# A change to a kernel

A Trainium2 kernel in raw Bass. Each change is traced through the code before it is run; then its result is given, and at the end why.

## The inputs

From the reference program:

~~~python
D_MODEL = 1024
BATCH = 1
SEQ = 256
DEPTH = 2
EPS = 1e-6
D_MIX = D_MODEL
LRU_WIDTH = D_MIX // 2
LRU_BLOCKS = 8
LRU_BLOCK_W = LRU_WIDTH // LRU_BLOCKS
LRU_C = 8.0
CONV_W = 4
N_HEADS = 8
QK_NOPE = 64
QK_ROPE = 32
V_HEAD = 64
Q_LORA = 256
KV_LORA = 128
ROPE_THETA = 10000.0
Q_BLOCK = 128
IN_SPLITS = (LRU_WIDTH, 2 * LRU_WIDTH, 2 * LRU_WIDTH + Q_LORA,
             2 * LRU_WIDTH + Q_LORA + KV_LORA)
IN_COLS = 2 * LRU_WIDTH + Q_LORA + KV_LORA + QK_ROPE
D_FF_DENSE = 2816
N_EXPERTS = 8
TOP_K = 2
D_FF_EXPERT = 1792
N_DENSE = (DEPTH + 1) // 2
N_MOE = DEPTH // 2
kernel_name = "hymba_rglru_mla_moe_trunk"
_drawn_inputs = setup_inputs
def setup_inputs(seed: int = 0) -> dict:
    key = jax.random.key(seed)
    ks = jax.random.split(key, 32)
    f32 = jnp.float32
    def nrm(k, shape, fan_in):
        return jax.random.normal(k, shape, f32) * (fan_in ** -0.5)
    def gain(k, shape):
        return 1.0 + 0.02 * jax.random.normal(k, shape, f32)
    def bias(k, shape):
        return 0.02 * jax.random.normal(k, shape, f32)
    u = jax.random.uniform(ks[10], (DEPTH, LRU_WIDTH), f32, minval=0.9, maxval=0.999)
    a0 = u ** (1.0 / LRU_C)
    lru_lambda = jnp.log(a0) - jnp.log1p(-a0)
    return {
        "x": jax.random.normal(ks[0], (BATCH, SEQ, D_MODEL), f32),
        "positions": jnp.broadcast_to(jnp.arange(SEQ, dtype=jnp.int32), (BATCH, SEQ)),
        "norm_mix": gain(ks[1], (DEPTH, D_MODEL)),
        "w_in": nrm(ks[2], (DEPTH, D_MODEL, IN_COLS), D_MODEL),
        "conv_w": nrm(ks[3], (DEPTH, CONV_W, LRU_WIDTH), CONV_W),
        "conv_b": bias(ks[4], (DEPTH, LRU_WIDTH)),
        "lru_wa": nrm(ks[5], (DEPTH, LRU_BLOCKS, LRU_BLOCK_W, LRU_BLOCK_W), LRU_BLOCK_W),
        "lru_ba": bias(ks[6], (DEPTH, LRU_BLOCKS, LRU_BLOCK_W)),
        "lru_wx": nrm(ks[7], (DEPTH, LRU_BLOCKS, LRU_BLOCK_W, LRU_BLOCK_W), LRU_BLOCK_W),
        "lru_bx": bias(ks[8], (DEPTH, LRU_BLOCKS, LRU_BLOCK_W)),
        "lru_lambda": lru_lambda,
        "q_norm": gain(ks[11], (DEPTH, Q_LORA)),
        "w_uq": nrm(ks[12], (DEPTH, Q_LORA, N_HEADS * (QK_NOPE + QK_ROPE)), Q_LORA),
        "kv_norm": gain(ks[13], (DEPTH, KV_LORA)),
        "w_ukv": nrm(ks[14], (DEPTH, KV_LORA, N_HEADS * (QK_NOPE + V_HEAD)), KV_LORA),
        "w_out": nrm(ks[15], (DEPTH, D_MIX, D_MODEL), D_MIX),
        "norm_ffn": gain(ks[16], (DEPTH, D_MODEL)),
        "dense_w_gate": nrm(ks[17], (N_DENSE, D_MODEL, D_FF_DENSE), D_MODEL),
        "dense_w_up": nrm(ks[18], (N_DENSE, D_MODEL, D_FF_DENSE), D_MODEL),
        "dense_w_down": nrm(ks[19], (N_DENSE, D_FF_DENSE, D_MODEL), D_FF_DENSE),
        "router_w": nrm(ks[20], (N_MOE, D_MODEL, N_EXPERTS), D_MODEL),
        "expert_w_gate": nrm(ks[21], (N_MOE, N_EXPERTS, D_MODEL, D_FF_EXPERT), D_MODEL),
        "expert_w_up": nrm(ks[22], (N_MOE, N_EXPERTS, D_MODEL, D_FF_EXPERT), D_MODEL),
        "expert_w_down": nrm(ks[23], (N_MOE, N_EXPERTS, D_FF_EXPERT, D_MODEL), D_FF_EXPERT),
        "norm_final": gain(ks[24], (D_MODEL,)),
    }
def setup_inputs(seed=0):
    import zlib
    import numpy as np
    out = dict(_drawn_inputs(seed))
    spreads = {}
    factors = {'lru_ba': 21.452, 'lru_bx': 8.0, 'q_norm': 5.045, 'kv_norm': 3.364, 'norm_final': 8.116}
    for name, (base, spread) in spreads.items():
        noise = np.random.default_rng([zlib.crc32(name.encode()), seed]).standard_normal(out[name].shape)
        drawn = base * np.exp(spread * noise) if base else spread * noise
        out[name] = __import__('jax').numpy.asarray(drawn.astype(out[name].dtype))
    for name, factor in factors.items():
        out[name] = (out[name] * factor).astype(out[name].dtype)
    return out
~~~

## The kernel

This version passes the check below. Parts that the changes do not touch are left out, as marked.

~~~python
import math
from contextlib import ExitStack
import numpy as np
import concourse.bass as bass
from concourse import mybir
P = 128
F32, F32R, I32, U32 = mybir.dt.float32, mybir.dt.float32r, mybir.dt.int32, mybir.dt.uint32
ALU = mybir.AluOpType
ACT = mybir.ActivationFunctionType
AX = mybir.AxisListType.X
EPS = 1e-6
CONV_W = 4
# ... lines 13 to 15 left out
HALF = QK_ROPE // 2
ROPE_THETA = 10000.0
TOP_K = 2
# ... lines 19 to 21 left out
CHUNK = 2048
FW = 256
MASKED = -1e30
def trunk(nc, x, positions, norm_mix, w_in, conv_w, conv_b, lru_wa, lru_ba, lru_wx, lru_bx,
          lru_lambda, q_norm, w_uq, kv_norm, w_ukv, w_out, norm_ffn, dense_w_gate, dense_w_up,
          dense_w_down, router_w, expert_w_gate, expert_w_up, expert_w_down, norm_final, out):
    DEPTH, D, IN_COLS = w_in.shape
    SEQ = x.shape[1]
    NB = SEQ // P
    KT = D // P
    LW = conv_w.shape[2]
    LT = LW // P
    QL, KVL = w_uq.shape[1], w_ukv.shape[1]
    CT = (QL + KVL) // P
    ZT = IN_COLS - 2 * LW
    E = expert_w_gate.shape[1]
# ... lines 38 to 43 stand in the diff
        order = []
        for s in range(units + 2):
            if s < units:
                order += [("gu", s, 0), ("gu", s, 1)]
# ... lines 48 to 50 left out
    DENSE_ORDER = ffn_order(DENSE_UNITS)
    EXPERT_ORDER = ffn_order(UNITS)
    FIRST = {("mix", 0): 0, ("dense", 0): MIX_CHUNKS,
             ("mix", 1): MIX_CHUNKS + len(DENSE_ORDER)}
    EXPERT0 = FIRST["mix", 1] + MIX_CHUNKS
    PER_JOB = len(EXPERT_ORDER)
    assert PER_JOB % RAW == 0 and PER_JOB % SPLIT == 0
    DENSE_U = DENSE_UNITS * NB
    SLOTS = 3
    ctx = ExitStack()
    with ctx:
        def sb(name, shape, dt=F32):
            return ctx.enter_context(nc.sbuf_tensor(name, shape, dt))
        def sem(name):
            return ctx.enter_context(nc.semaphore(name))
        raw = sb("raw", [P, RAW, CHUNK])
        w_hi = sb("w_hi", [P, SPLIT, CHUNK], F32R)
        w_lo = sb("w_lo", [P, SPLIT, CHUNK], F32R)
        xs = sb("xs", [P, NB, D])
        xn = sb("xn", [P, NB, D])
        act_hi = sb("act_hi", [P, KT, SEQ], F32R)
        act_lo = sb("act_lo", [P, KT, SEQ], F32R)
        sm_hi = sb("sm_hi", [P, SLOTS, NB, FW], F32R)
# ... lines 74 to 83 stand in the diff
        ts = sb("ts", [P, LT, SEQ])
        kcat = sb("kcat", [P, NB, N_HEADS, QK])
        vv = sb("vv", [P, NB, N_HEADS, V_HEAD])
        cn = tr[:, 0:CT, :].rearrange("p t n -> p (t n)").rearrange("p (b n) -> p b n", b=NB)
        qcat = xn[:, :, 0:N_HEADS * QK].rearrange("p b (h d) -> p b h d", h=N_HEADS)
        qkT = sb("qkT", [QK, 2, 2 * SEQ])
        pr = sb("pr", [P, 2, 3 * P])
        pT = sb("pT", [P, 2, 3 * P])
        rope_a = ts[:, 0, :].rearrange("p (h d) -> p h d", h=N_HEADS)
# ... lines 93 to 98 stand in the diff
        prm = sb("prm", [P, 102])
        lru_c = sb("lru_c", [P, 3, DEPTH * LT])
        pos_i = sb("pos_i", [P, NB], I32)
# ... lines 102 to 104 left out
        turn = yg[:, 1, 0:2 * NB * HALF].rearrange("p (w b n) -> p w b n", w=2, b=NB)
# ... lines 106 to 115 left out
        nmx = sb("nmx", [P, 2, 2])
        rs = sb("rs", [P, 2, 2])
        ri = sb("ri", [P, 2, 2])
# ... lines 119 to 143 stand in the diff
        landed = [sem(f"landed{i}") for i in range(RAW)]
        hi_made, lo_made = sem("hi_made"), sem("lo_made")
        used = sem("used")
        x_in, rows_in, pos_in, rw_in, wout_s = sem("x_in"), sem("rows_in"), sem("pos_in"), sem("rw_in"), sem("stored")
        bd_in, grow_in = sem("bd_in"), sem("grow_in")
        bd_zero, consts = sem("bd_zero"), sem("consts")
        prm_t, prm_r = sem("prm_t"), sem("prm_r")
        lam_e, lru_r = sem("lam_e"), sem("lru_r")
        angle_r, trig_r = sem("angle_r"), sem("trig_r")
        ss_r, rstd_r, xn_a, xn_v = sem("ss_r"), sem("rstd_r"), sem("xn_a"), sem("xn_v")
        nT, nT_hi, nT_lo = sem("nT"), sem("nT_hi"), sem("nT_lo")
        xl_r, yg_r = sem("xl_r"), sem("yg_r")
        zss_r, zrstd_r, cn_r, kr_r, kr_c = sem("zss_r"), sem("zrstd_r"), sem("cn_r"), sem("kr_r"), sem("kr_c")
        cT, cT_hi, cT_lo = sem("cT"), sem("cT_hi"), sem("cT_lo")
        q_c, q_r, k_a, k_v = sem("q_c"), sem("q_r"), sem("k_a"), sem("k_v")
        xc_r, gate_p, gate_t = sem("xc_r"), sem("gate_p"), sem("gate_t")
        sq_r, gin_r, gth_r, gg_r, iw_r = sem("sq_r"), sem("gin_r"), sem("gth_r"), sem("gg_r"), sem("iw_r")
        lru_o, lru_hi, lru_lo = sem("lru_o"), sem("lru_hi"), sem("lru_lo")
        qkT_p, qkT_r, s_p, s_r, p_r, pn_r, pT_p, pT_r, o_p, o_hi, o_lo = (
            sem("qkT_p"), sem("qkT_r"), sem("s_p"), sem("s_r"), sem("p_r"), sem("pn_r"), sem("pT_p"),
            sem("pT_r"), sem("o_p"), sem("o_hi"), sem("o_lo"))
        mix_r = sem("mix_r")
        gu_p, sg_r, hid_r, hT_p, hT_hi, hT_lo = (
            sem("gu_p"), sem("sg_r"), sem("hid_r"), sem("hT_p"), sem("hT_hi"), sem("hT_lo"))
        y_r = sem("y_r")
# ... lines 169 to 178 stand in the diff
            n = [0]
            def step(*ins):
                n[0] += 1
                ins[-1].then_inc(s, 1)
                eng.wait_ge(s, n[0])
# ... lines 184 to 190 left out
        def nth(first, c, i=0):
            return first + c + i * PER_JOB
# ... lines 193 to 203 left out
        def load_ffn(eng, order, first, gate, up, down, i=0):
            g, u = by_tile(gate), by_tile(up)
            d = down.rearrange("(s p j) n -> s p (j n)", p=P, j=2)
            for c, (kind, s, k) in enumerate(order):
                r = raw[:, raw_slot(first, c), :]
                eng.wait_ge(lo_made, nth(first, c, i) - RAW + 1)
# ... lines 210 to 212 left out
                        eng.dma_start(dst[:, :, w, :], src[:, 4 * k:4 * k + 4, s * FW:(s + 1) * FW]
                                      ).then_inc(landed[raw_slot(first, c)], 16)
                else:
# ... lines 216 to 224 stand in the diff
                if s >= 2:
                    chunk(c)
                    c += 1
                if s + 1 < units:
                    chunk(c)
                    c += 1
                if s >= 1:
                    turned(s - 1)
                if s + 1 < units:
# ... lines 234 to 239 stand in the diff
                    if b < nb - 1:
                        act.wait_ge(gu_p, s + 1)
                    else:
                        act.wait_ge(used, gu_done(s))
                    o = b if nb == 2 else s % 2
                    act.activation(sg[:, o, :], bank[4 + o][:, 0:FW], ACT.Silu).then_inc(sg_r, 1)
            def turned(s):
                for b in range(nb):
                    act.wait_ge(hT_p, u0 + nb * s + b + 1)
                    o = b if nb == 2 else s % 2
                    act.activation(sm_hi[:, s % SLOTS, b, :], bank[6 + o][:, 0:FW], ACT.Copy).then_inc(hT_hi, 1)
            return finish, turned
        def vec_unit_ops(dve, nb, u0):
            def finish(s):
                for b in range(nb):
                    dve.wait_ge(sg_r, u0 + nb * s + b + 1)
                    o = b if nb == 2 else s % 2
                    dve.tensor_tensor(hid[:, o, :], sg[:, o, :], bank[4 + o][:, FW:2 * FW], ALU.mult).then_inc(hid_r, 1)
            def turned(s):
                for b in range(nb):
                    dve.wait_ge(hT_hi, u0 + nb * s + b + 1)
                    o = b if nb == 2 else s % 2
                    dve.tensor_tensor(sm_lo[:, s % SLOTS, b, :], bank[6 + o][:, 0:FW],
                                      sm_hi[:, s % SLOTS, b, :].bitcast(F32), ALU.subtract).then_inc(hT_lo, 1)
            return finish, turned
        block = ctx.enter_context(nc.Block())
        @block.sync
        def _(sp):
# ... lines 268 to 283 left out
            def load_mix(l):
                first = FIRST["mix", l]
                for c, (wd, k, src) in enumerate(mix_sources(l)):
# ... lines 287 to 290 left out
                    for j in range(2):
                        ks, ns = ((slice(j * k // 2, (j + 1) * k // 2), slice(0, wd)) if k > 1 else
                                  (slice(0, 1), slice(j * wd // 2, (j + 1) * wd // 2)))
                        sp.dma_start(dst[:, ks, ns], src[:, ks, ns]).then_inc(landed[s], 16)
# ... lines 295 to 299 left out
            sp.wait_ge(bd_zero, 1)
            load_gates(0)
            load_mix(0)
            sp.wait_ge(gate_p, 1)
# ... lines 304 to 306 left out
            def job(i, e):
                load_ffn(sp, EXPERT_ORDER, EXPERT0, *(w[0, bass.ds(e, 1)].rearrange("o a b -> (o a) b")
                                                      for w in (expert_w_gate, expert_w_up, expert_w_down)), i=i)
# ... lines 310 to 318 stand in the diff
                sp.wait_ge(out_r, b + 1)
                sp.dma_start(out[0, b * P:(b + 1) * P, :], xn[:, b, :]).then_inc(wout_s, 16)
            sp.wait_ge(wout_s, 16 * NB)
        @block.gpsimd
        def _(pool):
# ... lines 324 to 330 left out
            pool.affine_select(out=ident[:], in_=ident[:], compare_op=ALU.not_equal, fill=1.0, base=0,
                               pattern=[[-1, P]], channel_multiplier=1)
# ... lines 333 to 336 left out
            pool.iota(i8[:], pattern=[[1, E]], base=0, channel_multiplier=0,
                      allow_small_or_imprecise_dtypes=True).then_inc(consts, 1)
# ... lines 339 to 342 left out
            for l in range(DEPTH):
# ... lines 344 to 359 left out
                pool.tensor_tensor(gg[:], gg[:], yg[:], ALU.mult).then_inc(gg_r, 1)
# ... lines 361 to 365 left out
            pool.wait_ge(lru_o, DEPTH)
            pool.dma_start(rw.rearrange("p (k e) -> p k e", k=KT), router_w[0].rearrange("(k p) e -> p k e", p=P)).then_inc(rw_in, 16)
            pool.dma_start(grow, norm_ffn[1].partition_broadcast(P)).then_inc(grow_in, 16)
            step(pool.memset(before, 1.0))
# ... lines 370 to 379 stand in the diff
        def _(act):
            step = stepper(act, a_ch)
            def hi(first, c, width=CHUNK, i=0):
                act.wait_ge(landed[raw_slot(first, c)], 32 * raw_turn(first, c, i))
                if isinstance(i, int) and i == 0 and first + c < SPLIT:
                    pass
                else:
                    act.wait_ge(used, nth(first, c, i) - SPLIT + 1)
                act.activation(w_hi[:, split_slot(first, c), 0:width], raw[:, raw_slot(first, c), 0:width],
                               ACT.Copy).then_inc(hi_made, 1)
# ... lines 390 to 395 left out
            def norm_split(k, gain0):
                for j in range(4):
                    act.wait_ge(nT, 4 * k + j + 1)
                    for t in range(2):
                        kt = 2 * j + t
                        ins = act.activation(act_hi[:, kt, :], bank[4 * (k % 2) + j][:, t * SEQ:(t + 1) * SEQ], ACT.Copy,
                                             scale=prm[:, gain0 + kt:gain0 + kt + 1])
# ... lines 403 to 410 left out
            for l in range(DEPTH):
# ... lines 412 to 458 left out
                for t in range(LT):
# ... lines 460 to 462 left out
                    ins = act.activation(tb[:, t, :], bank[4 + t // 2][:, (t % 2) * SEQ:(t % 2 + 1) * SEQ], ACT.Tanh,
                                         scale=0.5, bias=lru_c[:, 2, c:c + 1])
# ... lines 465 to 511 left out
                act.activation(act_hi[:, 0:LT, :], ts[:], ACT.Copy).then_inc(lru_hi, 1)
# ... lines 513 to 517 left out
                if l == 0:
                    f0 = FIRST["dense", 0]
# ... lines 520 to 555 stand in the diff
            step = stepper(dve, v_ch)
            def lo(first, c, width=CHUNK, i=0):
                s = split_slot(first, c)
                dve.wait_ge(hi_made, nth(first, c, i) + 1)
                dve.tensor_tensor(w_lo[:, s, 0:width], raw[:, raw_slot(first, c), 0:width],
                                  w_hi[:, s, 0:width].bitcast(F32), ALU.subtract).then_inc(lo_made, 1)
            def norm(k):
                dve.wait_ge(rstd_r, k + 1)
                dve.tensor_scalar(xn[:, 1, :], xs[:, 1, :], rstd[:, 1:2], None, ALU.mult).then_inc(xn_v, 1)
            def norm_split(k, gain0):
                for j in range(4):
                    dve.wait_ge(nT_hi, 4 * k + j + 1)
                    for t in range(2):
                        kt = 2 * j + t
# ... lines 570 to 612 left out
            for l in range(DEPTH):
# ... lines 614 to 728 left out
                dve.tensor_tensor(act_lo[:, 0:LT, :], ts[:], act_hi[:, 0:LT, :].bitcast(F32), ALU.subtract).then_inc(lru_lo, 1)
# ... lines 730 to 738 left out
                if l == 0:
                    f0 = FIRST["dense", 0]
# ... lines 741 to 747 stand in the diff
                            ins = dve.tensor_tensor(xs[:, b, 512 * j:512 * j + 512], xs[:, b, 512 * j:512 * j + 512], bank[2 * b + j][:], ALU.add)
                    ins.then_inc(y_r, 1)
# ... lines 750 to 755 stand in the diff
                ins = dve.max(top[:, b, :], lg[:, b, :])
            step(ins)
            dve.tensor_tensor(dif[:].unsqueeze(2), top[:, :, 0:1], top[:, :, 1:2], ALU.subtract).then_inc(lg_r, 1)
# ... lines 759 to 762 left out
            for b in range(NB):
                for k in range(TOP_K):
# ... lines 765 to 832 stand in the diff
            dve.wait_ge(xn_a, 2 * DEPTH + 1)
            for b in range(NB):
                dve.tensor_tensor(xn[:, b, :], xn[:, b, :], grow, ALU.mult).then_inc(out_r, 1)
        @block.tensor
        def _(pe):
            def chunk(first, c, i=0):
                pe.wait_ge(lo_made, nth(first, c, i) + 1)
                return split_slot(first, c)
# ... lines 841 to 844 left out
            def ffn_products(nb, units, order, first, u0, i):
                y0 = 0 if nb == 2 else 2
                def gate_up(s):
                    for b in range(nb):
                        if nb == 2 and s:
                            pe.wait_ge(hid_r, u0 + nb * (s - 1) + b + 1)
                        if nb == 1 and s != 1:
                            pe.wait_ge(hid_r, u0 + max(s - 1, 0))
                    for k in range(2):
                        c = order.index(("gu", s, k))
                        sl = chunk(first, c, i)
                        for b in range(nb):
                            o = bank[4 + (b if nb == 2 else s % 2)]
                            m = slice(b * P, (b + 1) * P)
                            for kk in range(4):
                                kt = 4 * k + kk
                                n = slice(kk * 2 * FW, (kk + 1) * 2 * FW)
                                ins = three(o[:], act_hi[:, kt, m], act_lo[:, kt, m], w_hi[:, sl, n], w_lo[:, sl, n],
                                            start=(kt == 0), stop=(kt == KT - 1))
                            if b == nb - 1:
                                ins.then_inc(used, 1)
                            elif k == 1:
                                ins.then_inc(gu_p, 1)
                def turn(s):
                    for b in range(nb):
                        u = u0 + nb * s + b
                        o = b if nb == 2 else s % 2
                        pe.wait_ge(hid_r, u + 1)
                        if nb == 2 and s:
                            pe.wait_ge(hT_lo, u - nb + 1)
                        if nb == 1 and s != 1:
                            pe.wait_ge(hT_lo, u0 + max(s - 1, 0))
                        h = hid[:, o, :].rearrange("p (n j) -> p j n", j=2)
                        for j in range(2):
                            ins = pe.transpose(bank[6 + o][:, j * P:(j + 1) * P], h[:, j, :], ident[:])
                        ins.then_inc(hT_p, 1)
                def down(s):
                    sl = chunk(first, order.index(("down", s, 0)), i)
                    for b in range(nb):
                        pe.wait_ge(hT_lo, u0 + nb * s + b + 1)
                        for j in range(2):
                            m = slice(j * P, (j + 1) * P)
                            for n in range(2):
                                w = slice(j * D + 512 * n, j * D + 512 * (n + 1))
                                ins = three(bank[y0 + 2 * b + n][:], sm_hi[:, s % SLOTS, b, m], sm_lo[:, s % SLOTS, b, m],
# ... lines 890 to 902 stand in the diff
                for kt in range(KT):
                    for b in range(NB):
                        c = (kt % 2) * SEQ + b * P
# ... lines 906 to 908 left out
            pe.wait_ge(consts, 1)
            pe.wait_ge(rows_in, 16 * 9)
            pe.transpose(bank[0][:, 0:102], rows, ident[0:102, 0:102]).then_inc(prm_t, 1)
            pe.wait_ge(prm_r, 1)
            for l in range(DEPTH):
# ... lines 914 to 916 left out
                for w in range(2):
                    for k in range(2):
# ... lines 919 to 922 left out
                        for kk in range(4):
                            kt = 4 * k + kk
# ... lines 925 to 930 left out
                for k in range(2):
# ... lines 932 to 934 left out
                    for kk in range(4):
                        kt = 4 * k + kk
# ... lines 937 to 1028 left out
                for c in range(4):
# ... lines 1030 to 1032 left out
                    for kk in range(2):
                        kt = 2 * c + kk
                        for b in range(NB):
                            for j in range(2):
                                m, n = slice(b * P, (b + 1) * P), slice(kk * D + 512 * j, kk * D + 512 * (j + 1))
                                ins = three(bank[2 * b + j][:], act_hi[:, kt, m], act_lo[:, kt, m], w_hi[:, s, n], w_lo[:, s, n],
                                            start=(kt == 0), stop=(kt == KT - 1))
                    ins.then_inc(used, 1)
# ... lines 1041 to 1047 stand in the diff
                for kt in range(KT):
                    ins = three(bank[0][:, b * E:(b + 1) * E], act_hi[:, kt, m], act_lo[:, kt, m], rw_hi[:, kt * E:(kt + 1) * E], rw_lo[:, kt * E:(kt + 1) * E],
                                start=(kt == 0), stop=(kt == KT - 1))
            ins.then_inc(lg_p, 1)
            pe.wait_ge(pick_r, 1)
            pe.wait_ge(consts, 2)
            pe.matmul(bank[1][:, 0:E], before, pick[:, 0, :], start=True, stop=True)
            pe.matmul(bank[1][:, E:2 * E], before, pick[:, 1, :], start=True, stop=False)
            pe.matmul(bank[1][:, E:2 * E], ones, pick[:, 0, :], start=False, stop=True)
# ... lines 1057 to 1089 stand in the diff
        'norm_final']
def kernel(**inputs):
    import concourse.bacc as _bacc
# ... lines 1093 to 1102 left out
~~~

## The check

Each version is built for the chip and then run in the instruction-level simulator with its race detector on. The run must end, and the outputs must be finite and agree with the reference within bounds. A version can fail by a data race, a semaphore race, a deadlock, NaN or inf, wrong values, a read of memory that it has not written, or a refusal by the build. The simulator fills memory that was never written with NaN and refuses most reads of bytes that still belong to an earlier tile.

## Change 1, to the kernel above

~~~diff
--- before.py
+++ after.py
@@ -38,6 +38,8 @@
     DENSE_UNITS = dense_w_gate.shape[2] // FW
     UNITS = expert_w_gate.shape[3] // FW
     SCALE = 1.0 / math.sqrt(QK)
+    MORE = (NB * P * TOP_K) // (P + 1)
+    JOBS = E + MORE
     assert NB == 2 and DEPTH == 2 and KT == 8 and LT == 4 and UNITS == 7 and SEQ == 256
     MIX_CHUNKS = 12
     def ffn_order(units):
@@ -74,10 +76,11 @@
         sm_lo = sb("sm_lo", [P, SLOTS, NB, FW], F32R)
         c_hi = sm_hi[:, :, 0, :]
         c_lo = sm_lo[:, :, 0, :]
-        xl = sb("xl", [P, LT, CONV_W - 1 + SEQ])
         xc = sb("xc", [P, LT, SEQ])
         yg = sb("yg", [P, LT, SEQ])
         gg = sb("gg", [P, LT, SEQ])
+        mixer_base = nc.sbuf_base
+        xl = sb("xl", [P, LT, CONV_W - 1 + SEQ])
         ta = sb("ta", [P, LT, SEQ])
         tb = sb("tb", [P, LT, SEQ])
         tr = sb("tr", [P, LT, SEQ])
@@ -93,6 +96,7 @@
         rope_b = ts[:, 1, :].rearrange("p (h d) -> p h d", h=N_HEADS)
         kr = sb("kr", [P, NB, QK_ROPE])
         gate_bd = sb("gate_bd", [P, 2, LT, P])
+        mixer_end = nc.sbuf_base
         ident = sb("ident", [P, P])
         mask = sb("mask", [P, 3 * P])
         rows = yg[0:102, 3, 0:P]
@@ -119,25 +123,34 @@
         grow = xc[:, :, :].rearrange("p t n -> p (t n)")
         sg = yg[:, 0:2, :]
         hid = yg[:, 2:4, :]
-        ysb = tr[:, :, :].rearrange("p t n -> p (t n)")
-        sel_s = ta[:, 0, :].rearrange("p (b n) -> p b n", b=NB)
-        sel_g = ta[:, 1, :].rearrange("p (b n) -> p b n", b=NB)
-        sel_t = ta[:, 2, :].rearrange("p (b n) -> p b n", b=NB)
+        expert_at = [mixer_base]
+        def over(name, shape, dt=F32R):
+            at = (expert_at[0] + 31) // 32 * 32
+            expert_at[0] = at + 4 * int(np.prod(shape[1:]))
+            assert expert_at[0] <= mixer_end
+            return nc.alloc_sbuf_tensor_at(name, shape, dt, offset=at)
+        xg_hi, xg_lo = over("xg_hi", [P, NB, D]), over("xg_lo", [P, NB, D])
+        y_hi, y_lo = over("y_hi", [P, D]), over("y_lo", [P, D])
+        sel = over("sel", [P, NB, P])
+        sel_t = over("sel_t", [P, NB, P])
+        xgain = over("xgain", [P, NB, D], F32)
+        wide = over("wide", [P, 2, MORE, NB, E], F32)
+        cur = over("cur", [P, 2, NB], F32)
+        ygate = over("ygate", [P, 1], F32)
         before = gg[:, 0, 0:P]
         ones = gg[:, 0, P:2 * P]
         slot = gg[:, 1, 0:P]
-        slot2 = gg[:, 1, P:2 * P]
         rw = gg[:, 3, 0:KT * E]
         rw_hi, rw_lo = (w[:, 0, 1, 0:KT * E] for w in (sm_hi, sm_lo))
         lg, top, topi, topf = (gg[:, 2, 16 * k:16 * k + 16].rearrange("p (b e) -> p b e", b=NB) for k in range(4))
         topi = topi.bitcast(U32)
         oh = gg[:, 2, 64:64 + 2 * NB * E].rearrange("p (k b e) -> p k b e", k=2, b=NB)
-        pick, gates, place = (gg[:, 3, 64 + 16 * k:80 + 16 * k].rearrange("p (b e) -> p b e", b=NB) for k in range(3))
+        pick = gg[:, 3, 64:80].rearrange("p (b e) -> p b e", b=NB)
+        gates, place = (gg[:, 3, 80 + NB * JOBS * k:80 + NB * JOBS * (k + 1)].rearrange("p (b e) -> p b e", b=NB) for k in range(2))
         i8 = sb("i8", [P, E])
         dif = sb("dif", [P, NB])
         tw = sb("tw", [P, 2, NB])
-        cur = sb("cur", [P, 2, NB])
-        jb = gg[0:1, 3, 128:128 + 4 * E].rearrange("p (k e) -> p k e", k=4)
+        jb = gg[:, 3, 160:160 + 8 * E].rearrange("p (k e) -> p k e", k=8)
         jf = sb("jf", [1, 4])
         jobs = sb("jobs", [1, 4], I32)
         bank = [ctx.enter_context(nc.psum_tensor(f"bank{i}", [P, 512], F32)) for i in range(8)]
@@ -169,10 +182,9 @@
         rw_h, rw_r, lg_p, lg_r, tw_r, pick_r, place_p, jobs_r, xg_r = (
             sem("rw_h"), sem("rw_r"), sem("lg_p"), sem("lg_r"), sem("tw_r"), sem("pick_r"),
             sem("place_p"), sem("jobs_r"), sem("xg_r"))
-        cur_r = sem("cur_r")
-        sel_r, xg_p, xg_hi, xg_lo, sT_p, sT_r, ye_r, sc_p, sc_r = (
-            sem("sel_r"), sem("xg_p"), sem("xg_hi"), sem("xg_lo"), sem("sT_p"), sem("sT_r"),
-            sem("ye_r"), sem("sc_p"), sem("sc_r"))
+        sel_r, xT_p, xT_hi, xT_lo, sT_p, sT_r, yg_hi, yg_lo, sc_p, sc_r, xg_h, xg_l, cur_r = (
+            sem("sel_r"), sem("xT_p"), sem("xT_hi"), sem("xT_lo"), sem("sT_p"), sem("sT_r"),
+            sem("yg_hi"), sem("yg_lo"), sem("sc_p"), sem("sc_r"), sem("xg_h"), sem("xg_l"), sem("cur_r"))
         out_r = sem("out_r")
         a_ch, v_ch, g_ch = sem("scalar_step"), sem("vector_step"), sem("pool_step")
         def stepper(eng, s):
@@ -216,9 +228,9 @@
                     for j in range(2):
                         h = slice(j * CHUNK // 2, (j + 1) * CHUNK // 2)
                         eng.dma_start(r[:, h], d[s][:, h]).then_inc(landed[raw_slot(first, c)], 16)
-        def ffn(ops, units, chunk, ahead):
+        def ffn(ops, units, chunk):
             finish, turned = ops
-            c = ahead
+            c = 2
             for s in range(units + 1):
                 if s >= 1:
                     finish(s - 1)
@@ -234,6 +246,37 @@
                     chunk(c)
                     c += 1
             chunk(c)
+        def job_start(ops, chunk, outputs, scattered):
+            finish, turned = ops
+            chunk(1)
+            outputs()
+            chunk(2)
+            chunk(3)
+            finish(0)
+            chunk(4)
+            chunk(5)
+            turned(0)
+            finish(1)
+            chunk(6)
+            scattered()
+        def job_rest(ops, chunk, matrix, gathered, next_chunk):
+            finish, turned = ops
+            chunk(7)
+            turned(1)
+            chunk(8)
+            for s in range(3, UNITS):
+                finish(s - 1)
+                chunk(3 * s)
+                chunk(3 * s + 1)
+                turned(s - 1)
+                if s == UNITS - 1:
+                    finish(s)
+                if s == 4:
+                    matrix()
+                chunk(3 * s + 2)
+            next_chunk()
+            turned(UNITS - 1)
+            gathered()
         def act_unit_ops(act, nb, u0, gu_done):
             def finish(s):
                 for b in range(nb):
@@ -310,9 +353,9 @@
             with sp.Fori(0, E) as i:
                 job(i, i)
             sp.wait_ge(jobs_r, 1)
-            more = sp.value_load(jobs[0:1, 0:1], min_val=0, max_val=3)
-            with sp.If(more > 0):
-                with sp.Fori(E, E + more) as i:
+            last = sp.value_load(jobs[0:1, 0:1], min_val=E - 1, max_val=E - 1 + MORE)
+            with sp.If(last > E - 1):
+                with sp.Fori(E, last + 1) as i:
                     e = sp.value_load(jobs[0:1, bass.ds(i - (E - 1), 1)], min_val=0, max_val=E - 1)
                     job(i, e)
             for b in range(NB):
@@ -370,10 +413,14 @@
             pool.affine_select(out=before, in_=before, compare_op=ALU.is_gt, fill=0.0, base=0,
                                pattern=[[1, P]], channel_multiplier=-1)
             pool.memset(ones, 1.0)
-            pool.iota(slot, pattern=[[1, P]], base=0, channel_multiplier=0, allow_small_or_imprecise_dtypes=True)
-            pool.iota(slot2, pattern=[[1, P]], base=P, channel_multiplier=0,
+            pool.iota(slot, pattern=[[1, P]], base=0, channel_multiplier=0,
                       allow_small_or_imprecise_dtypes=True).then_inc(consts, 1)
-            pool.wait_ge(xg_r, 1)
+            pool.wait_ge(xn_a, 2 * DEPTH)
+            pool.wait_ge(xn_v, 2 * DEPTH)
+            pool.wait_ge(grow_in, 16)
+            step(pool.tensor_tensor(xgain[:, 0, :], xn[:, 0, :], grow, ALU.mult))
+            step(pool.tensor_tensor(xgain[:, 1, :], xn[:, 1, :], grow, ALU.mult))
+            pool.nop().then_inc(xg_r, 1)
             pool.dma_start(grow, norm_final.partition_broadcast(P)).then_inc(grow_in, 16)
             rms(2 * DEPTH)
         @block.scalar
@@ -520,36 +567,53 @@
                     hi(f0, 0)
                     hi(f0, 1)
                     norm_split(1, 16)
-                    ffn(act_unit_ops(act, NB, 0, lambda s: nth(f0, DENSE_ORDER.index(("gu", s, 1))) + 1), DENSE_UNITS, lambda c: hi(f0, c), 2)
+                    ffn(act_unit_ops(act, NB, 0, lambda s: nth(f0, DENSE_ORDER.index(("gu", s, 1))) + 1), DENSE_UNITS, lambda c: hi(f0, c))
                 else:
                     act.wait_ge(rw_in, 16)
                     act.activation(rw_hi, rw, ACT.Copy).then_inc(rw_h, 1)
                     norm_split(3, 24)
+                    hi(EXPERT0, 0)
+                    hi(EXPERT0, 1)
+                    hi(EXPERT0, 2)
                     act.wait_ge(lg_r, 1)
                     act.activation(tw[:, 0, :], dif[:], ACT.Tanh, scale=0.5).then_inc(tw_r, 1)
-            def job(i):
-                hi(EXPERT0, 0, i=i)
-                hi(EXPERT0, 1, i=i)
-                act.wait_ge(xg_p, i + 1)
-                for j in range(2):
-                    ins = act.activation(act_hi[:, 4 * j:4 * j + 4, 0:P],
-                                         bank[j][:].rearrange("p (k n) -> p k n", k=4), ACT.Copy)
-                ins.then_inc(xg_hi, 1)
-                act.wait_ge(sT_p, i + 1)
-                act.activation(sel_t, bank[7][:, 0:NB * P].rearrange("p (b n) -> p b n", b=NB), ACT.Copy).then_inc(sT_r, 1)
-                ffn(act_unit_ops(act, 1, DENSE_U + UNITS * i, lambda s: nth(EXPERT0, EXPERT_ORDER.index(("gu", s, 1)), i) + 1), UNITS, lambda c: hi(EXPERT0, c, i=i), 2)
+                    act.wait_ge(xg_r, 1)
+                    act.activation(xg_hi[:], xgain[:], ACT.Copy).then_inc(xg_h, 1)
+            def unit_ops(j):
+                return act_unit_ops(act, 1, DENSE_U + UNITS * j,
+                                    lambda s: nth(EXPERT0, EXPERT_ORDER.index(("gu", s, 1)), j) + 1)
+            def gathered(j):
+                act.wait_ge(xT_p, j + 1)
+                for k in range(2):
+                    ins = act.activation(act_hi[:, 4 * k:4 * k + 4, 0:P],
+                                         bank[k][:].rearrange("p (k n) -> p k n", k=4), ACT.Copy)
+                ins.then_inc(xT_hi, 1)
+            def outputs(i):
                 act.wait_ge(used, nth(EXPERT0, PER_JOB, i))
-                for j in range(2):
-                    ins = act.activation(ysb[:, 512 * j:512 * j + 512], bank[2 + j][:], ACT.Copy)
-                ins.then_inc(ye_r, 1)
-            with act.Fori(0, E) as i:
-                job(i)
+                for k in range(2):
+                    ins = act.activation(y_hi[:, 512 * k:512 * k + 512], bank[2 + k][:], ACT.Copy, scale=ygate[:, 0:1])
+                ins.then_inc(yg_hi, 1)
+            def matrix(j):
+                act.wait_ge(sT_p, j + 1)
+                act.wait_ge(sc_p, j)
+                act.activation(ygate[:], bank[6][:, 2 * P:2 * P + 1], ACT.Copy)
+                act.activation(sel_t[:], bank[7][:, NB * P:2 * NB * P].rearrange("p (b n) -> p b n", b=NB),
+                               ACT.Copy).then_inc(sT_r, 1)
+            def job(i, more):
+                job_rest(unit_ops(i), lambda c: hi(EXPERT0, c, i=i), lambda: None,
+                         lambda: gathered(i + 1) if more else None,
+                         lambda: hi(EXPERT0, 0, i=i + 1) if more else None)
+                if more:
+                    job_start(unit_ops(i + 1), lambda c: hi(EXPERT0, c, i=i + 1), lambda: outputs(i), lambda: matrix(i + 1))
+            gathered(0)
+            job_start(unit_ops(0), lambda c: hi(EXPERT0, c) if c > 2 else None, lambda: None, lambda: matrix(0))
             act.wait_ge(jobs_r, 1)
-            more = act.value_load(jobs[0:1, 0:1], min_val=0, max_val=3)
-            with act.If(more > 0):
-                with act.Fori(E, E + more) as i:
-                    job(i)
-            act.wait_ge(sc_r, (E + more) * 4)
+            last = act.value_load(jobs[0:1, 0:1], min_val=E - 1, max_val=E - 1 + MORE)
+            with act.Fori(0, last) as i:
+                job(i, True)
+            job(last, False)
+            outputs(last)
+            act.wait_ge(sc_r, last + 1)
             norm(2 * DEPTH)
         @block.vector
         def _(dve):
@@ -741,7 +805,7 @@
                     lo(f0, 0)
                     lo(f0, 1)
                     norm_split(1, 16)
-                    ffn(vec_unit_ops(dve, NB, 0), DENSE_UNITS, lambda c: lo(f0, c), 2)
+                    ffn(vec_unit_ops(dve, NB, 0), DENSE_UNITS, lambda c: lo(f0, c))
                     dve.wait_ge(used, FIRST["mix", 1])
                     for b in range(NB):
                         for j in range(2):
@@ -750,6 +814,7 @@
             dve.wait_ge(rw_h, 1)
             dve.tensor_tensor(rw_lo, rw, rw_hi.bitcast(F32), ALU.subtract).then_inc(rw_r, 1)
             norm_split(3, 24)
+            lo(EXPERT0, 0)
             dve.wait_ge(lg_p, 1)
             step(dve.tensor_copy(lg, bank[0][:, 0:NB * E].rearrange("p (b e) -> p b e", b=NB)))
             for b in range(NB):
@@ -765,68 +830,97 @@
                     ins = dve.tensor_scalar(oh[:, k, b, :], i8[:], topf[:, b, k:k + 1], None, ALU.is_equal)
             step(ins)
             dve.tensor_tensor(pick, oh[:, 0], oh[:, 1], ALU.add).then_inc(pick_r, 1)
+            lo(EXPERT0, 2)
             dve.wait_ge(tw_r, 1)
             dve.tensor_scalar(tw[:, 1, :], tw[:, 0, :], -0.5, 0.5, ALU.mult, ALU.add).then_inc(tw_r, 1)
             dve.wait_ge(tw_r, 2)
             step(dve.tensor_scalar(tw[:, 0, :], tw[:, 0, :], 0.5, 0.5, ALU.mult, ALU.add))
             for b in range(NB):
-                ins = dve.tensor_scalar(gates[:, b, :], oh[:, 0, b, :], tw[:, 0, b:b + 1], None, ALU.mult)
+                ins = dve.tensor_scalar(gates[:, b, 0:E], oh[:, 0, b, :], tw[:, 0, b:b + 1], None, ALU.mult)
             step(ins)
             for b in range(NB):
-                ins = dve.scalar_tensor_tensor(out=gates[:, b, :], in0=oh[:, 1, b, :], scalar=tw[:, 1, b:b + 1], in1=gates[:, b, :],
+                ins = dve.scalar_tensor_tensor(out=gates[:, b, 0:E], in0=oh[:, 1, b, :], scalar=tw[:, 1, b:b + 1], in1=gates[:, b, 0:E],
                                                op0=ALU.mult, op1=ALU.add)
             step(ins)
+            lo(EXPERT0, 1)
             dve.wait_ge(place_p, 1)
-            step(dve.scalar_tensor_tensor(out=place, in0=bank[1][:, 0:NB * E].rearrange("p (b e) -> p b e", b=NB), scalar=1.0,
-                                          in1=pick, op0=ALU.add, op1=ALU.mult))
-            step(dve.tensor_scalar(place, place, -1.0, None, ALU.add))
-            over, upto, idx, hit = (jb[:, k, :] for k in range(4))
-            step(dve.tensor_scalar(over, bank[1][0:1, NB * E:(NB + 1) * E], P + 0.5, None, ALU.is_gt))
+            step(dve.scalar_tensor_tensor(out=place[:, :, 0:E], in0=bank[1][:, 0:NB * E].rearrange("p (b e) -> p b e", b=NB),
+                                          scalar=1.0, in1=pick, op0=ALU.add, op1=ALU.mult))
+            step(dve.tensor_scalar(place[:, :, 0:E], place[:, :, 0:E], -1.0, None, ALU.add))
+            def matrix(j):
+                if not isinstance(j, int):
+                    dve.wait_ge(sT_p, j)
+                for b in range(NB):
+                    dve.tensor_copy(cur[:, 0, b:b + 1], place[:, b, bass.ds(j, 1)])
+                    ins = dve.tensor_copy(cur[:, 1, b:b + 1], gates[:, b, bass.ds(j, 1)])
+                ins.then_inc(cur_r, 1)
+                dve.wait_ge(cur_r, j + 1)
+                for b in range(NB):
+                    ins = dve.tensor_scalar(sel[:, b, :], slot, cur[:, 0, b:b + 1], None, ALU.is_equal)
+                ins.then_inc(sel_r, 1)
+            dve.wait_ge(consts, 2)
+            matrix(0)
+            dve.wait_ge(xg_h, 1)
+            dve.tensor_tensor(xg_lo[:], xgain[:], xg_hi[:].bitcast(F32), ALU.subtract).then_inc(xg_l, 1)
+            over, upto = (jb[:, k, :] for k in range(2))
+            hit = [jb[:, 2 + j, :] for j in range(MORE)]
+            step(dve.tensor_scalar(over, bank[1][:, NB * E:(NB + 1) * E], P + 0.5, None, ALU.is_gt))
             step(dve.tensor_tensor_scan(upto, over, over, 0.0, ALU.add, ALU.max))
-            step(dve.memset(jf[:], 0.0))
-            step(dve.tensor_copy(jf[:, 0:1], upto[:, E - 1:E]))
-            for j in range(3):
-                step(dve.tensor_scalar(idx, upto, float(j + 1), None, ALU.is_equal))
-                step(dve.tensor_tensor(idx, idx, over, ALU.mult))
-                step(dve.tensor_tensor(hit, idx, i8[0:1, :], ALU.mult))
-                step(dve.tensor_reduce(jf[:, j + 1:j + 2], hit, AX, ALU.add))
+            for j in range(MORE):
+                ins = dve.scalar_tensor_tensor(out=hit[j], in0=upto, scalar=float(j + 1), in1=over, op0=ALU.is_equal, op1=ALU.mult)
+            step(ins)
+            dve.tensor_scalar(jf[:, 0:1], upto[0:1, E - 1:E], float(E - 1), None, ALU.add)
+            for j in range(MORE):
+                ins = dve.tensor_tensor(jb[0:1, 5 + j, :], hit[j][0:1], i8[0:1, :], ALU.mult)
+            step(ins)
+            step(dve.tensor_reduce(jf[:, 1:1 + MORE], jb[0:1, 5:5 + MORE, :], AX, ALU.add))
             dve.tensor_copy(jobs[:], jf[:]).then_inc(jobs_r, 1)
-            dve.wait_ge(grow_in, 16)
-            for b in range(NB):
-                ins = dve.tensor_tensor(xn[:, b, :], xn[:, b, :], grow, ALU.mult)
-            ins.then_inc(xg_r, 1)
-            def job(i, e, slots):
-                for b in range(NB):
-                    dve.tensor_copy(cur[:, 0, b:b + 1], place[:, b, bass.ds(e, 1)])
-                    ins = dve.tensor_copy(cur[:, 1, b:b + 1], gates[:, b, bass.ds(e, 1)])
-                ins.then_inc(cur_r, 1)
-                dve.wait_ge(cur_r, i + 1)
-                for b in range(NB):
-                    dve.tensor_scalar(sel_s[:, b, :], slots, cur[:, 0, b:b + 1], None, ALU.is_equal)
-                    ins = dve.tensor_scalar(sel_g[:, b, :], slots, cur[:, 0, b:b + 1], cur[:, 1, b:b + 1], ALU.is_equal, ALU.mult)
-                ins.then_inc(sel_r, 1)
-                lo(EXPERT0, 0, i=i)
-                lo(EXPERT0, 1, i=i)
-                dve.wait_ge(xg_hi, i + 1)
-                for j in range(2):
-                    a = slice(4 * j, 4 * j + 4)
-                    ins = dve.tensor_tensor(act_lo[:, a, 0:P], bank[j][:].rearrange("p (k n) -> p k n", k=4),
+            for j in range(MORE):
+                for b in range(NB):
+                    dve.scalar_tensor_tensor(out=wide[:, 0, j, b, :], in0=place[:, b, 0:E], scalar=1.0 - P, in1=hit[j], op0=ALU.add, op1=ALU.mult)
+                    ins = dve.tensor_tensor(wide[:, 1, j, b, :], gates[:, b, 0:E], hit[j], ALU.mult)
+            step(ins)
+            for j in range(MORE):
+                dve.tensor_reduce(place[:, :, E + j], wide[:, 0, j], AX, ALU.add)
+                ins = dve.tensor_reduce(gates[:, :, E + j], wide[:, 1, j], AX, ALU.add)
+            step(ins)
+            step(dve.tensor_scalar(place[:, :, E:E + MORE], place[:, :, E:E + MORE], -1.0, None, ALU.add))
+            def gathered(j):
+                dve.wait_ge(xT_hi, j + 1)
+                for k in range(2):
+                    a = slice(4 * k, 4 * k + 4)
+                    ins = dve.tensor_tensor(act_lo[:, a, 0:P], bank[k][:].rearrange("p (k n) -> p k n", k=4),
                                             act_hi[:, a, 0:P].bitcast(F32), ALU.subtract)
-                ins.then_inc(xg_lo, 1)
-                ffn(vec_unit_ops(dve, 1, DENSE_U + UNITS * i), UNITS, lambda c: lo(EXPERT0, c, i=i), 2)
-                for b in range(NB):
+                ins.then_inc(xT_lo, 1)
+            def outputs(i):
+                dve.wait_ge(yg_hi, i + 1)
+                for k in range(2):
+                    w = slice(512 * k, 512 * k + 512)
+                    ins = dve.scalar_tensor_tensor(out=y_lo[:, w], in0=bank[2 + k][:], scalar=ygate[:, 0:1],
+                                                   in1=y_hi[:, w].bitcast(F32), op0=ALU.mult, op1=ALU.subtract)
+                ins.then_inc(yg_lo, 1)
+            def add(i):
+                dve.wait_ge(sc_p, i + 1)
+                for b in (1, 0):
                     for j in range(2):
-                        dve.wait_ge(sc_p, 4 * i + 2 * b + j + 1)
-                        dve.tensor_tensor(xs[:, b, 512 * j:512 * j + 512], xs[:, b, 512 * j:512 * j + 512], bank[j][:],
-                                          ALU.add).then_inc(sc_r, 1)
-            dve.wait_ge(consts, 2)
-            with dve.Fori(0, E) as i:
-                job(i, i, slot)
-            more = dve.value_load(jobs[0:1, 0:1], min_val=0, max_val=3)
-            with dve.If(more > 0):
-                with dve.Fori(E, E + more) as i:
-                    e = dve.value_load(jobs[0:1, bass.ds(i - (E - 1), 1)], min_val=0, max_val=E - 1)
-                    job(i, e, slot2)
+                        ins = dve.tensor_tensor(xs[:, b, 512 * j:512 * j + 512], xs[:, b, 512 * j:512 * j + 512],
+                                                bank[2 * b + j][:], ALU.add)
+                ins.then_inc(sc_r, 1)
+            def job(i, more):
+                job_rest(vec_unit_ops(dve, 1, DENSE_U + UNITS * i), lambda c: lo(EXPERT0, c, i=i),
+                         lambda: matrix(i + 1) if more else None, lambda: gathered(i + 1) if more else None,
+                         lambda: lo(EXPERT0, 0, i=i + 1) if more else None)
+                if more:
+                    job_start(vec_unit_ops(dve, 1, DENSE_U + UNITS * (i + 1)), lambda c: lo(EXPERT0, c, i=i + 1),
+                              lambda: outputs(i), lambda: add(i))
+            gathered(0)
+            job_start(vec_unit_ops(dve, 1, DENSE_U), lambda c: lo(EXPERT0, c) if c > 2 else None, lambda: None, lambda: None)
+            last = dve.value_load(jobs[0:1, 0:1], min_val=E - 1, max_val=E - 1 + MORE)
+            with dve.Fori(0, last) as i:
+                job(i, True)
+            job(last, False)
+            outputs(last)
+            add(last)
             norm(2 * DEPTH)
             dve.wait_ge(grow_in, 32)
             dve.wait_ge(xn_v, 2 * DEPTH + 1)
@@ -890,13 +984,7 @@
                                             w_hi[:, sl, w], w_lo[:, sl, w], start=(s == 0 and j == 0),
                                             stop=(s == units - 1 and j == 1))
                     ins.then_inc(used, 1)
-                for s in range(units + 2):
-                    if s < units:
-                        gate_up(s)
-                    if 1 <= s <= units:
-                        turn(s - 1)
-                    if s >= 2:
-                        down(s - 2)
+                return gate_up, turn, down
             def norm_turn(k):
                 pe.wait_ge(xn_a, k + 1)
                 pe.wait_ge(xn_v, k + 1)
@@ -1041,7 +1129,14 @@
                 norm_turn(2 * l + 1)
                 pe.wait_ge(nT_lo, 8 * l + 8)
                 if l == 0:
-                    ffn_products(NB, DENSE_UNITS, DENSE_ORDER, FIRST["dense", 0], 0, 0)
+                    gate_up, turn, down = ffn_products(NB, DENSE_UNITS, DENSE_ORDER, FIRST["dense", 0], 0, 0)
+                    for s in range(DENSE_UNITS + 2):
+                        if s < DENSE_UNITS:
+                            gate_up(s)
+                        if 1 <= s <= DENSE_UNITS:
+                            turn(s - 1)
+                        if s >= 2:
+                            down(s - 2)
             pe.wait_ge(rw_r, 1)
             for b in range(NB):
                 m = slice(b * P, (b + 1) * P)
@@ -1057,33 +1152,62 @@
             for b in range(NB):
                 ins = pe.matmul(bank[1][:, 2 * E:3 * E], ones, pick[:, b, :], start=(b == 0), stop=(b == NB - 1))
             ins.then_inc(place_p, 1)
-            pe.wait_ge(xg_r, 1)
-            def job(i):
-                pe.wait_ge(sel_r, i + 1)
+            def products(j):
+                return ffn_products(1, UNITS, EXPERT_ORDER, EXPERT0, DENSE_U + UNITS * j, j)
+            def gather(j):
+                pe.wait_ge(sel_r, j + 1)
                 for kt in range(KT):
+                    f = slice(kt * P, (kt + 1) * P)
                     for b in range(NB):
-                        ins = pe.matmul(bank[kt // 4][:, (kt % 4) * P:(kt % 4 + 1) * P], xn[:, b, kt * P:(kt + 1) * P],
-                                        sel_s[:, b, :], start=(b == 0), stop=(b == NB - 1))
-                ins.then_inc(xg_p, 1)
-                for b in range(NB):
-                    ins = pe.transpose(bank[7][:, b * P:(b + 1) * P], sel_g[:, b, :], ident[:])
+                        for x_part in (xg_hi, xg_lo):
+                            ins = pe.matmul(bank[kt // 4][:, (kt % 4) * P:(kt % 4 + 1) * P], x_part[:, b, f], sel[:, b, :],
+                                            start=(b == 0 and x_part is xg_hi), stop=(b == NB - 1 and x_part is xg_lo))
+                ins.then_inc(xT_p, 1)
+            def scatter(i):
+                pe.wait_ge(yg_lo, i + 1)
+                for b in (1, 0):
+                    for j in range(2):
+                        w = slice(512 * j, 512 * (j + 1))
+                        pe.matmul(bank[2 * b + j][:], sel_t[:, b, :], y_lo[:, w], start=True, stop=False)
+                        ins = pe.matmul(bank[2 * b + j][:], sel_t[:, b, :], y_hi[:, w], start=False, stop=True)
+                ins.then_inc(sc_p, 1)
+            def job_begin(j):
+                gate_up, turn, down = products(j)
+                pe.wait_ge(xT_lo, j + 1)
+                gate_up(0)
+                gate_up(1)
+                for b in range(NB):
+                    pe.transpose(bank[7][:, (NB + b) * P:(NB + b + 1) * P], sel[:, b, :].bitcast(F32), ident[:])
+                for b in range(NB):
+                    ins = pe.matmul(bank[6][:, 2 * P:2 * P + 1], sel[:, b, :].bitcast(F32), cur[:, 1, b:b + 1],
+                                    start=(b == 0), stop=(b == NB - 1))
                 ins.then_inc(sT_p, 1)
-                pe.wait_ge(xg_lo, i + 1)
-                pe.wait_ge(sT_r, i + 1)
-                ffn_products(1, UNITS, EXPERT_ORDER, EXPERT0, DENSE_U + UNITS * i, i)
-                pe.wait_ge(ye_r, i + 1)
-                for b in range(NB):
-                    for j in range(2):
-                        if b:
-                            pe.wait_ge(sc_r, 4 * i + j + 1)
-                        pe.matmul(bank[j][:], sel_t[:, b, :], ysb[:, 512 * j:512 * (j + 1)], start=True, stop=True).then_inc(sc_p, 1)
-            with pe.Fori(0, E) as i:
-                job(i)
+                turn(0)
+            def job(i, more):
+                gate_up, turn, down = products(i)
+                for s in range(2, UNITS):
+                    gate_up(s)
+                    turn(s - 1)
+                    if s == 2:
+                        pe.wait_ge(sc_r, i)
+                        pe.wait_ge(sT_r, i + 1)
+                    down(s - 2)
+                if more:
+                    gather(i + 1)
+                turn(UNITS - 1)
+                down(UNITS - 2)
+                down(UNITS - 1)
+                if more:
+                    job_begin(i + 1)
+                scatter(i)
+            pe.wait_ge(xg_l, 1)
+            gather(0)
+            job_begin(0)
             pe.wait_ge(jobs_r, 1)
-            more = pe.value_load(jobs[0:1, 0:1], min_val=0, max_val=3)
-            with pe.If(more > 0):
-                with pe.Fori(E, E + more) as i:
-                    job(i)
+            last = pe.value_load(jobs[0:1, 0:1], min_val=E - 1, max_val=E - 1 + MORE)
+            with pe.Fori(0, last) as i:
+                job(i, True)
+            job(last, False)
 _INS = ['x', 'positions', 'norm_mix', 'w_in', 'conv_w', 'conv_b', 'lru_wa', 'lru_ba', 'lru_wx', 'lru_bx',
         'lru_lambda', 'q_norm', 'w_uq', 'kv_norm', 'w_ukv', 'w_out', 'norm_ffn', 'dense_w_gate',
         'dense_w_up', 'dense_w_down', 'router_w', 'expert_w_gate', 'expert_w_up', 'expert_w_down',
~~~

### Trace

1. The hunks, in order.
 - MORE and JOBS are added.
 - `xl` moves below `mixer_base`, and `mixer_end` follows `gate_bd`.
 - `over` lays xg_hi, xg_lo, y_hi, y_lo, sel, sel_t, xgain, wide, cur and ygate on the mixer bytes. gates, place and jb are re-cut in `gg[:, 3]`.
 - Semaphores are renamed or added: xT_*, yg_*, xg_h, xg_l.
 - `ffn` loses `ahead`; `job_start` and `job_rest` are added.
 - SP reads `last` instead of `more`.
 - Pool builds xgain and increments xg_r.
 - ACT calls hi(EXPERT0, 0..2) early and runs pipelined jobs.
 - DVE calls lo(EXPERT0, ..) early, builds the overflow columns of place and gates, and runs pipelined jobs.
 - PE gets gather, job_begin, scatter and pipelined jobs.

2. Space and slices. MORE = 512 // 129 = 3, so JOBS = 11. pick is 64:80, gates 80:102, place 102:124 and jb 160:224, all inside 256 and disjoint. The overlay needs 3·8192 + 2·4096 + 2·1024 + 384 + 16 + 4 = 35,220 bytes before padding. The mixer region is 4144 + 3·4096 + 4096 + 6144 + 4096 + 4096 + 2·3072 + 256 + 4096 = 45,360. It fits.

3. Does an overlaid buffer meet a live mixer access? xgain is the first overlay written by Pool, after `pool.wait_ge(xn_a, 2 * DEPTH)` and xn_v. Those normalised rows follow layer 1's output products, which follow attention. The printed chain closes it. sel and cur are written by DVE still later.

4. Values of the overflow jobs. For place 130 with hit 1: (130 + 1 - 128)·1 - 1 = 2, the right slot. Place -1 gives -129, and a missed expert gives 0 - 1 = -1; neither matches a slot. jf[0] = upto + 7 is `last`, and job 8 reads jobs[1] through `i - (E - 1)`. The arithmetic holds.

5. Is jobs read by DVE's value_load before its copy is complete? `gathered(0)` increments xT_lo after that copy on the in-order DVE queue, PE waits on xT_lo before gate_up(0), and finish(0) waits on sg_r, which depends on gate_up. The load comes after finish(0), so it is ordered.

6. Job-to-job reuse, i = 0 then 1 then last. matrix(j) on DVE waits sT_p >= j, so PE has read sel and cur of job j-1. ACT's matrix(j) waits sc_p >= j, so scatter(j-1) has read sel_t, y_hi and y_lo, and yg_lo before that covers DVE's read of ygate. PE's job(i) waits sc_r >= i before down(0) rewrites banks 2 and 3, and gather(i+1) rewrites banks 0 and 1 later still. scatter(i) into banks 0 and 1 follows xT_lo >= i+2 in job_begin. These close.

7. Bank 7: the transposes write columns 256:512, which ACT copies in matrix(j), after hi(6). PE's turn(1) writes bank 7 columns 0:256. In job(i) at s = 2 the order is gate_up(2), turn(1), and only then `pe.wait_ge(sT_r, i + 1)`. turn(1) waits on hid_r u0+2 and, at s == 1, on no hT_lo. hid_r u0+2 needs ACT's finish(1), which precedes matrix(j) on ACT. Nothing printed orders ACT's read before PE's write in that bank. The Trainium skill's PSUM page says disjoint columns of one bank and quadrant still collide. In time, ACT normally runs ahead of gate_up(2)'s matmuls, so this is a possible conflict.

8. Bank 6: DVE's turned(0) subtracts from bank 6 after hT_hi, while ACT goes on to finish(1), hi(6) and then reads bank 6 column 256 for ygate. No printed wait makes ACT's read follow DVE's. It is the same kind of possible conflict.

9. The early chunks. On ACT: hi(EXPERT0, 0), hi 1, hi 2, in order, so hi_made counts match the chunks. On DVE, in text order: `lo(EXPERT0, 0)` after norm_split(3), `lo(EXPERT0, 2)` after pick_r, and `lo(EXPERT0, 1)` after the gates. Does the order matter? Each lo waits hi_made >= nth + 1 and does `.then_inc(lo_made, 1)`. With B = EXPERT0 chunks already made, lo_made reads B+1 after chunk 0, B+2 after chunk 2 and B+3 after chunk 1.

10. Who reads that count by chunk number? PE: `pe.wait_ge(lo_made, nth(first, c, i) + 1)`. For c = 1 it wants B+2, which is met before w_lo of chunk 1 exists. But gate_up(0) sits behind `pe.wait_ge(xT_lo, j + 1)`, whose increment comes after lo(1) on DVE. PE is covered.

11. SP: `eng.wait_ge(lo_made, nth(first, c, i) - RAW + 1)` before the DMA into `raw_slot(first, c)`. For c = RAW + 1 the wait is lo_made >= B + 2, meant as "chunk 1 has been consumed". It is met when chunks 0 and 2 are done. The slot helpers are in left-out lines, but raw has RAW slots and the wait's distance of RAW says that chunk RAW + 1 takes chunk 1's slot. PER_JOB = 21 is a multiple of RAW, so the turn is whole; RAW + 1 lies within the job for RAW 3 or 7.

12. Does anything else hold that DMA back? SP issues chunk RAW (wait B+1, met by lo 0) and then chunk RAW + 1. The load does not wait on hi_made, used or jobs_r; jobs_r is waited on only after the E loop. On DVE, between lo(2) and lo(1) stand waits on tw_r (ACT's Tanh), a step, two gate steps and more. lo(1) then reads `raw[:, raw_slot(first, 1), 0:CHUNK]`. So the DMA writes that slot with no order against DVE's read, and the window is several instructions wide. If the bytes land first, w_lo of chunk 1 becomes new weights minus the old w_hi, which gives wrong products for expert 0.

13. Is the next wait wrong too? For c = RAW + 2, SP wants B+3, reached after lo(1), when chunks 0 to 2 are all done. Only chunk 1's slot is exposed, once, at the first job.

14. Weighing. The out-of-order lo calls against a counting semaphore leave a DMA write unordered with a DVE read on every schedule, met before the first expert product. The bank 6 and 7 overlaps come later and are of the same class. The wrong values would only be a consequence. The forecast is a reported data race on raw.

Verdict before the run: it fails with a data race (chance of passing: 5 in 100).

### Result

The version failed with a data race.

~~~text
RaceCondition: Single-core race (core 0)
READ(raw) without proper synchronization with prior op WRITE(raw) that updates landed2 to 304, but this READ only waited on landed2 >= 288. The prior op is SDMA packets on HWDGE queue of SP (qSPDynamicHW) engines 0,1,2,3,4,5,6,7,8,9,10,11,12,13,14,15 (#150 on engine 0).
Prior Instruction I-334 :  SP DMACopy out=[dt.float32@raw_set+4096:[[14336, 128], [512, 4], [1, 256]], R64[SP_bcreg0_lo:SP_bcreg0_hi]] in=[dt.float32@in_expert_w_gate_set:R[SP_tmp_332][[1792, 128], [229376, 4], [1, 256]], R64[SP_bcreg0_lo:SP_bcreg0_hi]] queue=qSPDynamicHW mode=Copy oob_is_err=True cce_op=AluOpType.bypass single_packet=False ant_dge_precooked=True  update:S[landed2]+=16
Current Instruction I-2528 : DVE TensorTensor wait:S[hi_made]>=59 out=[dt.float32r@w_lo_set+2048:[[6144, 128], [1, 2048]]] in=[dt.float32@raw_set+4096:[[14336, 128], [1, 2048]], dt.float32@w_hi_set+2048:[[6144, 128], [1, 2048]]] op=AluOpType.subtract  update:S[lo_made]++1
~~~

## Trying a fix

Steps 9 to 12 found it: hi_made>=59 is the read by lo(EXPERT0, 1), raw offset 4096 is slot 2, and landed2 reaching 304 belongs to chunk 8. Consecutive lo calls cure it. Separately, over reads bank[1] after xg_l releases gather(0), so that read moves ahead of matrix(0).

~~~diff
--- before.py
+++ after.py
@@ -831,5 +831,5 @@
             step(ins)
             dve.tensor_tensor(pick, oh[:, 0], oh[:, 1], ALU.add).then_inc(pick_r, 1)
-            lo(EXPERT0, 2)
+            lo(EXPERT0, 1)
             dve.wait_ge(tw_r, 1)
             dve.tensor_scalar(tw[:, 1, :], tw[:, 0, :], -0.5, 0.5, ALU.mult, ALU.add).then_inc(tw_r, 1)
@@ -843,5 +843,5 @@
                                                op0=ALU.mult, op1=ALU.add)
             step(ins)
-            lo(EXPERT0, 1)
+            lo(EXPERT0, 2)
             dve.wait_ge(place_p, 1)
             step(dve.scalar_tensor_tensor(out=place[:, :, 0:E], in0=bank[1][:, 0:NB * E].rearrange("p (b e) -> p b e", b=NB),
@@ -859,11 +859,11 @@
                     ins = dve.tensor_scalar(sel[:, b, :], slot, cur[:, 0, b:b + 1], None, ALU.is_equal)
                 ins.then_inc(sel_r, 1)
+            over, upto = (jb[:, k, :] for k in range(2))
+            step(dve.tensor_scalar(over, bank[1][:, NB * E:(NB + 1) * E], P + 0.5, None, ALU.is_gt))
             dve.wait_ge(consts, 2)
             matrix(0)
             dve.wait_ge(xg_h, 1)
             dve.tensor_tensor(xg_lo[:], xgain[:], xg_hi[:].bitcast(F32), ALU.subtract).then_inc(xg_l, 1)
-            over, upto = (jb[:, k, :] for k in range(2))
             hit = [jb[:, 2 + j, :] for j in range(MORE)]
-            step(dve.tensor_scalar(over, bank[1][:, NB * E:(NB + 1) * E], P + 0.5, None, ALU.is_gt))
             step(dve.tensor_tensor_scan(upto, over, over, 0.0, ALU.add, ALU.max))
             for j in range(MORE):
~~~

Each lo_made value now means that all chunks up to it were read, so the DMA of chunk 8 waits for chunk 1. ACT makes chunks 0, 1 and 2 before lg_r, so the swap adds no cycle. The moved step completes before sel_r and xg_l, and needs only place_p. No count or space changes. The bank 6 and bank 7 overlaps of steps 7 and 8 and the left-out lines remain the risk. Chance of passing: 77 in 100.

The patched version failed with a data race.

~~~text
PsumBankConflict: PSUM bank conflict (core 0): DVE READ(bank6) and the earlier Activation READ(bank6) both use PSUM bank 6, partitions 0-31, and nothing orders them: the earlier instruction is Activation instruction #304 and engine DVE is only synchronized with Activation instructions through #301. Two engines may not access one 2048-byte PSUM bank within the same 32-partition quadrant at the same time, reads included and whether or not their bytes overlap (here partitions 0-127 on Activation and 0-127 on DVE): the bank is one single-ported RAM per partition and the hardware does not arbitrate. On trn2 the NEFF runs to completion and NRT reports TRAINIUM_NC_ERROR_TYPE_PSUM_COLLISION (NRT_EXEC_COMPLETED_WITH_ERR, code 1004), a colliding read can return corrupted data and a colliding Activation or DVE write is mostly dropped; measured for every pairing of a PE write, an Activation read or write and a DVE read or write in one block, clean across quadrants and across banks. Order the two with a semaphore wait, or put them on different banks. (neuron-cc's scheduler fences such pairs, in a
~~~

### A second try, on top of the first

The first race is gone and the run got further, to the bank 6 conflict that step 8 raised. After turned(0), ACT runs finish(1), hi(6) and the ygate copy, likely #301 to #304. DVE's turned(0) waits only on hT_hi, so it knows #301 but not #304. The change put ygate's column in bank[6] with no wait for that DVE read. ACT's matrix(j) has to wait for hT_lo of unit 0, DENSE_U + UNITS * j + 1. Step 7 found the same slip in bank 7: sel_t is copied from it while PE's turn(1) may write it. The sT_r wait stands after turn(1) and has to come before it. Waits keep the layout; every bank has another use in the job. The message is cut after its advice.

~~~diff
--- before.py
+++ after.py
@@ -597,4 +597,5 @@
                 act.wait_ge(sT_p, j + 1)
                 act.wait_ge(sc_p, j)
+                act.wait_ge(hT_lo, DENSE_U + UNITS * j + 1)
                 act.activation(ygate[:], bank[6][:, 2 * P:2 * P + 1], ACT.Copy)
                 act.activation(sel_t[:], bank[7][:, NB * P:2 * NB * P].rearrange("p (b n) -> p b n", b=NB),
@@ -1188,8 +1189,8 @@
                 for s in range(2, UNITS):
                     gate_up(s)
-                    turn(s - 1)
                     if s == 2:
                         pe.wait_ge(sc_r, i)
                         pe.wait_ge(sT_r, i + 1)
+                    turn(s - 1)
                     down(s - 2)
                 if more:
~~~

DVE's turned(0) needs only ACT work before matrix(j), and neither matrix(j) nor add(i - 1) needs turn(1), so the new waits close no cycle. sT_r then orders both ACT reads before turn(1) and turn(2). Banks 0 to 5 are handed over by xT_lo, yg_lo, sc_r and hid_r. No count or space changes. Remaining risks are left-out lines, such as scratch overlaid by the new buffers, and the later overflow path. Chance of passing: 77 in 100.

The patched version passed the check.

The run confirms that the four edits (the order of the `lo` calls, the `over` move, the `hT_lo` wait, and the move of the `sc_r` and `sT_r` waits) together pass the check; the patched version was not run on a chip. No run tested the `over` move or the `sT_r` move alone. The patch cures both reported faults and keeps the pipelined jobs. It orders slightly more than needed: the `sc_r` wait has to come only before `down(0)`, yet `turn(1)` now stands behind it too and can no longer overlap DVE's `add(i - 1)`.

## Why change 1 failed

The rule comes from the code: one counting semaphore stands for chunks in order. The kernel before the change called lo(0) then lo(1) in order inside `job`.

The second fault's rule is the one that step 7 takes from the Trainium skill's PSUM page: two engines may not access one bank and quadrant together, reads included. Before the change PE waited on `sT_r` before a job's `ffn_products`, and ACT read nothing else from bank 6 between a unit's two reads.

The `over` move obeys the same need for order: the read of bank 1 has to be done before `gather(0)` may write there.

On a chip the DMA could land first and give a wrong `w_lo`: by the DMA page the DMA engines wait on no semaphore, so only a wait on the issuing SP can hold the DMA back, and SP's wait was already met while DVE still had several waits before `lo(EXPERT0, 1)` (not run).

The trace in hindsight. Steps 9 to 12 decided the first race and hold. Its message bears out the shared slot that step 11 inferred from left-out helpers. Step 12's "does not wait on hi_made, used" rested partly on left-out lines; the reported race agrees with it.

Step 3 is false in "sel and cur are written by DVE still later": no printed wait orders `matrix(0)` after `xgain`; `place_p` puts it after the router products, which keeps the conclusion.

Step 8's doubt was reported once the first race was gone, so it was a fault. Step 7's holds by the printed code and was mended before any run reported it. The trace missed a further pair: in the failing version DVE reads bank 1 for `over` only after it raises `xg_l`, and PE's `gather(0)`, which waits on `xg_l` and `sel_r`, overwrites that bank with no order against the read. The patched version does that read before `matrix(0)`.

To carry over. When calls that increment a counting semaphore are hoisted or interleaved, check that their program order still equals the index order every waiter assumes, including the loader that recycles the slots, or that another wait covers that waiter, as `xT_lo` covered PE here. When new data moves into a PSUM bank already in use, check the order of every pair of engines on that bank and quadrant, reads included.
